# A change to a kernel

A Trainium2 kernel in Tile. Each change is traced through the code before it is run; then its result is given, and at the end why.

## The inputs

From the reference program:

~~~python
D_MODEL = 2048
BATCH = 1
SEQ = 256
DEPTH = 2
GRID_W = 64
CTX_LEN = 256
N_EVEN = (DEPTH + 1) // 2
N_ODD = DEPTH // 2
EPS = 1e-6
HY_WIDTH = D_MODEL // 2
HY_ORDER = 2
HY_SHORT = 3
HY_BANDS = 16
HY_EMB = 2 * HY_BANDS + 1
HY_FFN = 64
HY_TARGET = 1e-2
HY_FAST_PCT = 0.3
HY_SLOW_PCT = 1.5
S5_WIDTH = D_MODEL // 2
S5_GROUP = 16
S5_GROUPS = S5_WIDTH // S5_GROUP
S5_STATE = 64
S5_DT_MIN = 1e-3
S5_DT_MAX = 1e-1
EVEN_IN = (HY_ORDER + 2) * HY_WIDTH + 2 * S5_WIDTH
EVEN_MIX = HY_WIDTH + S5_WIDTH
DA_HEAD = 64
DA_HEADS = D_MODEL // (2 * DA_HEAD)
DA_QK = DA_HEADS * 2 * DA_HEAD
DA_V = DA_HEADS * 2 * DA_HEAD
ODD_IN = 2 * DA_QK + 2 * DA_V
Q_BLOCK = 128
ROPE_BASE = 10000.0
kernel_name = 'hybrid_hyena_s5_diffattn_dit'
~~~

The reference program's inputs, by name, type and shape:

~~~text
x: float32 [1, 256, 2048]
c: float32 [1, 2048]
ctx: float32 [1, 256, 2048]
c_ctx: float32 [2048]
mod_w: float32 [2, 2048, 6144]
mod_b: float32 [2, 6144]
norm_w: float32 [2, 2048]
ev_in_w: float32 [1, 2048, 6144]
ev_out_w: float32 [1, 2048, 2048]
hy_conv_w: float32 [1, 3, 3072]
hy_conv_b: float32 [1, 3072]
hy_w1: float32 [1, 33, 64]
hy_b1: float32 [1, 64]
hy_w2: float32 [1, 64, 64]
hy_b2: float32 [1, 64]
hy_w3: float32 [1, 64, 4096]
hy_b3: float32 [1, 4096]
hy_freq: float32 [1, 2, 64]
hy_skip: float32 [1, 2, 1024]
s5_a_re: float32 [1, 2, 64, 64]
s5_a_im: float32 [1, 2, 64, 64]
s5_log_dt: float32 [1, 2, 64]
s5_b_re: float32 [1, 2, 64, 64, 16]
s5_b_im: float32 [1, 2, 64, 64, 16]
s5_c_re: float32 [1, 2, 64, 16, 64]
s5_c_im: float32 [1, 2, 64, 16, 64]
s5_d: float32 [1, 1024]
s5_glu_w: float32 [1, 1024, 1024]
s5_glu_b: float32 [1, 1024]
od_in_w: float32 [1, 2048, 8192]
od_out_w: float32 [1, 2048, 2048]
da_q_norm: float32 [1, 64]
da_k_norm: float32 [1, 64]
da_lq1: float32 [1, 64]
da_lk1: float32 [1, 64]
da_lq2: float32 [1, 64]
da_lk2: float32 [1, 64]
da_subln: float32 [1, 128]
~~~

## The kernel

This version passes the check below. Parts that the changes do not touch are left out, as marked.

~~~python
import math
from contextlib import ExitStack, nullcontext
import numpy as np
import concourse.bass as bass
import concourse.tile as tile
from concourse import mybir
from concourse._compat import with_exitstack
F32 = mybir.dt.float32
F32R = mybir.dt.float32r
I32 = mybir.dt.int32
AF = mybir.ActivationFunctionType
ALU = mybir.AluOpType
MULT, ADD, SUB = ALU.mult, ALU.add, ALU.subtract
D = 2048
N = 256
EPS = 1e-6
LAM_INIT = 0.8 - 0.6 * math.exp(-0.3)
INV2PI = 0.15915494309189535
PI_A, PI_B, PI_C = 6.28125, 1.9350051879882812e-3, 3.0199159819567528e-7
LOG2E = 1.4426950408889634
LN2A, LN2B = 0.693359375, -2.12194440054690583e-4
MAGIC = 12582912.0
PI_LO = 3.1415925
def split12(x):
    x = np.asarray(x, np.float64)
    m, e = np.frexp(x)
    hi = np.ldexp(np.rint(m * 4096.0), e - 12)
    return np.stack([hi, x - hi], axis=1).astype(np.float32)
def constants():
# ... lines 30 to 51 left out
    for h, p in enumerate((pos // 64, pos % 64)):
        a = p.astype(np.float32)[:, None] * fr[None, :]
        for q in range(2):
            s = slice(h * 32 + q * 16, h * 32 + q * 16 + 16)
            cos[:, s] = np.cos(a)
            sin[:, s] = np.sin(a) * (1 if q else -1)
# ... lines 58 to 60 left out
    return {
        "pick": pick,
        "ident": np.eye(128, dtype=np.float32),
        "dft": np.ascontiguousarray(dft, np.float32),
        "idft": np.ascontiguousarray(idft, np.float32),
# ... lines 66 to 69 left out
class K:
    def __init__(self, tc, pool, psum):
        self.tc, self.nc, self.pools, self.psum, self.n = tc, tc.nc, [pool], psum, 0
    def t(self, shape, tag, dt=F32, bufs=1):
        self.n += 1
        return self.pools[-1].tile(list(shape), dt, name=f"{tag}_{self.n}", tag=tag, bufs=bufs)
    def m(self, shape, tag, dt=F32, bufs=1):
        self.n += 1
        return self.pools[0].tile(list(shape), dt, name=f"{tag}_{self.n}", tag=tag, bufs=bufs)
    def e(self, shape, tag, dt=F32, bufs=1):
        self.n += 1
        return self.pools[1].tile(list(shape), dt, name=f"{tag}_{self.n}", tag=tag, bufs=bufs)
    def bank(self, tag, shape=(128, 512)):
        self.n += 1
        return self.psum.tile(list(shape), F32, name=f"ps_{tag}_{self.n}", tag=tag,
                              bufs=2)
def mm3(nc, out, lhs, rhs, start, stop):
    (lh, ll), (rh, rl) = lhs, rhs
    nc.tensor.matmul(out, lh, rh, start=start, stop=False)
    nc.tensor.matmul(out, lh, rl, start=False, stop=False)
    nc.tensor.matmul(out, ll, rh, start=False, stop=stop)
def reduce_angle(k, x, shape, tag):
    v = k.nc.vector
    n = k.t(shape, tag + "_n")
    v.tensor_scalar(n, x, INV2PI, MAGIC, op0=MULT, op1=ADD)
    v.tensor_scalar(n, n, MAGIC, None, op0=SUB)
    for c in (PI_A, PI_B, PI_C):
        v.scalar_tensor_tensor(x, n, -c, x, op0=MULT, op1=ADD)
    v.tensor_scalar(x, x, PI_LO, -PI_LO, op0=ALU.min, op1=ALU.max)
def horner(v, o, x, cs):
    v.tensor_scalar(o, x, cs[-1], 1.0, op0=MULT, op1=ADD)
    for c in cs[-2::-1]:
        v.tensor_tensor(o, o, x, op=MULT)
        v.tensor_scalar(o, o, c, 1.0, op0=MULT, op1=ADD)
# ... lines 104 to 116 left out
def rsqrt(k, x, shape, tag):
    v = k.nc.vector
    y, t = k.t(shape, tag + "y", bufs=2), k.t(shape, tag + "t", bufs=2)
    k.nc.scalar.activation(t, x, AF.Sqrt)
    v.reciprocal(y, t)
    v.tensor_tensor(t, y, y, op=MULT)
    v.tensor_tensor(t, t, x, op=MULT)
    v.tensor_scalar(t, t, -0.5, 1.5, op0=MULT, op1=ADD)
    v.tensor_tensor(y, y, t, op=MULT)
    return y
def pair(k, src, shape, th, tl, bufs, pool=None):
    f = pool or k.t
    hi = f(shape, th, F32R, bufs)
    lo = f(shape, tl, F32R, bufs)
    k.nc.scalar.copy(hi, src)
    k.nc.vector.tensor_tensor(lo, src, hi.bitcast(F32), op=SUB)
    return hi, lo
def weights(k, src, shape, first=True):
    with k.tc.high_priority() if first else nullcontext():
        raw = k.m(shape, "raw", bufs=RAW)
        k.nc.sync.dma_start(raw, src)
        return pair(k, raw, shape, "whi", "wlo", SPL, k.m)
RAW, SPL = 3, 3
STEPS_E, STEPS_H, HF = 1, 1, 2
GW = 2
E0 = 4
CUTS = (16, 24, 32, 36, 37)
SU0 = 0
BLOCKS, AHEAD = (512, 512, 512, 512), 2
def s5_params(k, A, ident, P, LS, bscr, cscr):
    nc = k.nc
    v = nc.vector
    S = [128, 64]
# ... lines 150 to 157 left out
    for i in range(2):
        src = araw[:, i][:, None, :].to_broadcast([128, 2, 64])
        v.tensor_scalar(o[:, i].rearrange("q (u p) -> q u p", u=2), src, dt, None, op0=MULT)
        v.tensor_copy(o[:, 2 + i].rearrange("q (u p) -> q u p", u=2), src)
    b = k.bank("wk")
    for i in range(4):
        nc.tensor.transpose(b[:, i * 128:(i + 1) * 128], o[:, i], ident)
    PT = k.t([128, 4, 64], "s5pt")
    bv = b.rearrange("q (i a h c) -> q i a h c", i=4, a=16, h=2)
# ... lines 167 to 191 left out
    L = k.t([128, 2, 9, 64], "s5L")
# ... lines 193 to 215 left out
    def powers(o0, n, a):
        xr, xi = L[:, 0, 1:1 + n], L[:, 1, 1:1 + n]
        yr, yi = (L[:, r, a][:, None, :].to_broadcast([128, n, 64]) for r in range(2))
        zr, zi, w = L[:, 0, o0:o0 + n], L[:, 1, o0:o0 + n], u1[:, :n]
        v.tensor_tensor(zr, xr, yr, op=MULT)
        v.tensor_tensor(w, xi, yi, op=MULT)
        v.tensor_tensor(zr, zr, w, op=SUB)
        v.tensor_tensor(zi, xr, yi, op=MULT)
        v.tensor_tensor(w, xi, yr, op=MULT)
        v.tensor_tensor(zi, zi, w, op=ADD)
# ... lines 226 to 229 left out
    for n in range(9):
        v.tensor_copy(P[:, :, 0, :, 8 - n], Lg[:, :, n, 0])
        v.tensor_copy(P[:, :, 1, :, n], Lg[:, :, n, 1])
    v.tensor_copy(LS[:, 0], L[:, 0, 8][:, None, :].to_broadcast([128, 2, 64]))
    v.tensor_copy(LS[:, 1, 0], L[:, 1, 8])
    v.tensor_scalar(LS[:, 1, 1], L[:, 1, 8], -1.0, None, op0=MULT)
    for r, nm in enumerate(("s5_c_re", "s5_c_im")):
        CT = k.t([128, 16, 64], "s5C", bufs=2)
        Cn = k.t([128, 16, 2, 64], "s5n")
        nc.scalar.dma_start(Cn[:, :, 0], A[nm][0].rearrange("d (e g) c p -> (g c) (d e) p", e=8))
        nc.scalar.copy(Cn[:, :, 1], Cn[:, :, 0])
        for q4 in range(4):
            b = k.bank("wk")
            for j in range(4):
                nc.tensor.transpose(b[:, j * 128:(j + 1) * 128], Cn[:, q4 * 4 + j].rearrange("q u p -> q (u p)"), ident)
            bv = b.rearrange("q (j h c) -> q j h c", j=4, h=2)
            for h in range(2):
                e = nc.scalar.copy if (q4 + h) % 2 else v.tensor_copy
                e(CT[64 * h:64 * h + 64, q4 * 4:q4 * 4 + 4], bv[64 * h:64 * h + 64, :, h])
        nc.sync.dma_start(cscr[:, r * 1024:r * 1024 + 1024], CT.rearrange("p a c -> p (a c)"))
    BT = []
    for r, nm in enumerate(("s5_b_re", "s5_b_im")):
        BT.append(k.t([128, 64, 16], "s5C", bufs=2))
        Bn = k.t([128, 2, 1024], "s5n")
        nc.scalar.dma_start(Bn[:, 0], A[nm][0].rearrange("d g p c -> (d g) (p c)"))
        nc.scalar.copy(Bn[:, 1], Bn[:, 0])
        for c4 in range(4):
            b = k.bank("wk")
            for j in range(4):
                nc.tensor.transpose(b[:, j * 128:(j + 1) * 128],
                                    Bn.rearrange("q u (p c) -> q (u p) c", c=16)[:, :, c4 * 4 + j], ident)
            bv = b.rearrange("q (j a h c) -> q j a h c", j=4, a=16, h=2)
            for h in range(2):
                e = nc.scalar.copy if (c4 + h) % 2 else v.tensor_copy
                e(BT[r][64 * h:64 * h + 64, :, c4 * 4:c4 * 4 + 4].rearrange("q (a c) j -> q j a c", a=16),
                  bv[64 * h:64 * h + 64, :, :, h])
    w = k.t([128, 2, 64, 16], "s5n")
    frb, fib = (f[:, :, None].to_broadcast([128, 64, 16]) for f in (fr, fi))
    v.tensor_tensor(w[:, 0], BT[1], fib, op=MULT)
    v.tensor_tensor(w[:, 1], BT[0], fib, op=MULT)
    v.tensor_tensor(BT[0], BT[0], frb, op=MULT)
    v.tensor_tensor(BT[1], BT[1], frb, op=MULT)
    v.tensor_tensor(BT[0], BT[0], w[:, 0], op=SUB)
    v.tensor_tensor(BT[1], BT[1], w[:, 1], op=ADD)
    for r in range(2):
        nc.sync.dma_start(bscr[:, r * 1024:r * 1024 + 1024], BT[r].rearrange("p a c -> p (a c)"))
def s5_load(k, scr, ct, tag="s5b"):
    x = k.t([128, 2, 2, 4, 16], tag, bufs=2)
    k.nc.sync.dma_start(x.rearrange("p r d g c -> p (r d) (g c)"),
                        scr.rearrange("p (x e y) -> p x e y", x=4, e=8)[:, :, ct])
    return x
def s5_load_u(k, uscr, ct):
    U = k.t([128, 8, 64], "s5U", bufs=2)
    b = uscr[ct * 128:ct * 128 + 128]
    k.nc.sync.dma_start(U, bass.AP(tensor=b.tensor, offset=b.offset, ap=[[64, 128], [16 * 512, 8], [1, 64]]))
    return U
def cprod(k, zr, zi, xr, xi, yr, yi, shape, negate):
    v = k.nc.vector
    t = k.t(shape, "s5t", bufs=2)
    v.tensor_tensor(zr, xr, yr, op=MULT)
    v.tensor_tensor(t, xi, yi, op=MULT)
    v.tensor_tensor(zr, zr, t, op=SUB)
    t = k.t(shape, "s5t", bufs=2)
    v.tensor_tensor(zi, xr, yi, op=MULT)
    v.tensor_tensor(t, xi, yr, op=MULT)
    if negate:
        v.scalar_tensor_tensor(zi, zi, -1.0, t, op0=MULT, op1=SUB)
    else:
        v.tensor_tensor(zi, zi, t, op=ADD)
def s5_state_in(k, P, bscr, uscr, ct, hc, W, ident):
    nc = k.nc
    v = nc.vector
    g0 = ct * 4
    B, U = s5_load(k, bscr, ct), s5_load_u(k, uscr, ct)
    for d in range(2):
        H = k.t([128, 2, 4, 16, 8], "s5HG", bufs=4)
        s0 = 1 - d
        Pr, Pi = (P[:, r, d, g0:g0 + 4, s0:s0 + 8][:, :, None, :].to_broadcast([128, 4, 16, 8]) for r in range(2))
        Br, Bi = (B[:, r, d][:, :, :, None].to_broadcast([128, 4, 16, 8]) for r in range(2))
        cprod(k, H[:, 0], H[:, 1], Br, Bi, Pr, Pi, [128, 4, 16, 8], False)
        HT = k.t([128, 2, 4, 128], "s5T", bufs=2)
        for r in range(2):
            b = k.bank("tp")
            for j in range(4):
                nc.tensor.transpose(b[:, j * 128:(j + 1) * 128], H[:, r, j].rearrange("p a b -> p (a b)"), ident)
            (nc.vector.tensor_copy if r else nc.scalar.copy)(HT[:, r].rearrange("p a b -> p (a b)"), b)
        wb = k.bank("wk", [128, 2, 4, 64])
        for r in range(2):
            for j in range(4):
                for h in range(2):
                    nc.tensor.matmul(wb[64 * h:64 * h + 64, r, j], HT[:, r, j, 64 * h:64 * h + 64], U[:, h * 4 + j],
                                     start=True, stop=True)
        for r in range(2):
            Wv = W[:, :, d, r, hc * 4:hc * 4 + 4].rearrange("p m g -> p g m")
            if d == 0:
                nc.scalar.copy(Wv[:, :, 1:65], wb[:, r])
            else:
                v.tensor_copy(Wv[:, :, 0:64], wb[:, r])
def s5_scan(k, LS, W, half, eng):
    Lh = k.t([128, 2, 2, 2, 16], "s5Lh")
    for a in range(2):
        for d in range(2):
            eng.tensor_copy(Lh[:, a, d], LS[:, a, :, d * 32 + half * 16:d * 32 + half * 16 + 16])
    def at(sf, sb, twice=False):
        b = W[:, sf]
        dims = ([[0, 2]] if twice else []) + [[(sb - sf) * 64 + 32, 2], [1, 32]]
        return bass.AP(tensor=b.tensor, offset=b.offset, ap=[list(b.ap[0])] + dims)
    eng.memset(W[:, 0, 0], 0.0)
    eng.memset(W[:, 32, 1], 0.0)
    def step(cf, cb, nf, nb):
        t = k.t([128, 2, 2, 32], "s5st", bufs=2)
        eng.tensor_tensor(t, Lh.rearrange("p a d r g -> p a d (r g)"), at(cf, cb, True), op=MULT)
        eng.tensor_tensor(t[:, 0], t[:, 0], at(nf, nb), op=ADD)
        b = t[:, 1]
        swapped = bass.AP(tensor=b.tensor, offset=b.offset + 16, ap=[list(b.ap[0]), [32, 2], [-16, 2], [1, 16]])
        eng.tensor_tensor(at(nf, nb).rearrange("p d (r g) -> p d r g", r=2),
                          t[:, 0].rearrange("p d (r g) -> p d r g", r=2), swapped, op=ADD)
    for j in range(32):
        step(j, 32 - j, j + 1, 31 - j)
    eng.tensor_copy(W[:, 64, 1], W[:, 0, 1])
    for j in range(31):
        step(32 + j, 64 - j, 33 + j, 63 - j)
def s5_out(k, P, bscr, cscr, uscr, td, ct, hc, W, ident):
    nc = k.nc
    v = nc.vector
    g0 = ct * 4
    B, C, U = s5_load(k, bscr, ct), s5_load(k, cscr, ct, "s5c"), s5_load_u(k, uscr, ct)
    Gs = []
    kb = k.bank("wk", [128, 2, 128])
    for d in range(2):
        G = k.t([128, 2, 4, 9, 16], "s5HG", bufs=4)
        Pr, Pi = (P[:, r, d, g0:g0 + 4][:, :, :, None].to_broadcast([128, 4, 9, 16]) for r in range(2))
        Cr, Ci = (C[:, r, d][:, :, None, :].to_broadcast([128, 4, 9, 16]) for r in range(2))
        cprod(k, G[:, 0], G[:, 1], Cr, Ci, Pr, Pi, [128, 4, 9, 16], True)
        Gs.append(G)
        sl = slice(1 - d, 9 - d)
        Bd = k.t([128, 2, 4, 32], "s5Bd", bufs=1)
        nc.gpsimd.memset(Bd, 0.0)
        for h in range(2):
            v.tensor_copy(Bd[64 * h:64 * h + 64, :, :, 16 * h:16 * h + 16], B[64 * h:64 * h + 64, :, d])
        for r in range(2):
            for j in range(4):
                nc.tensor.matmul(kb[32 * j:32 * j + 32, d], Bd[:, r, j], G[:, r, j, sl], start=r == 0, stop=r == 1)
    ks = k.t([128, 15, 16], "s5ks", bufs=1)
    kv = kb.rearrange("q d (e c) -> q d e c", c=16)
    nc.scalar.copy(ks[:, 0:8], kv[:, 0])
    nc.scalar.copy(ks[:, 8:15], kv[:, 1, 1:8])
    v.tensor_tensor(ks[:, 7], ks[:, 7], kv[:, 1, 0], op=ADD)
    b = ks[:, 0]
    nc.sync.dma_start(td, bass.AP(tensor=b.tensor, offset=b.offset, ap=[list(b.ap[0]), [16, 8], [1, 128]]))
    T = k.t([128, 8, 128], "s5T", bufs=2)
    nc.sync.dma_start(T, bass.AP(tensor=td.tensor, offset=td.offset, ap=[[128, 128], [16 * 1024, 8], [1, 128]]))
    yb = k.bank("wk", [128, 4, 128])
    for j in range(4):
        for h in range(2):
            nc.tensor.matmul(yb[64 * h:64 * h + 64, j], U[:, h * 4 + j], T[:, j * 2 + h], start=True, stop=False)
        for d in range(2):
            for r in range(2):
                for h in range(2):
                    s = slice(64 * h, 64 * h + 64)
                    nc.tensor.matmul(yb[s, j], W[s, d:d + 64, d, r, hc * 4 + j], Gs[d][s, r, j, d:d + 8],
                                     start=False, stop=d == 1 and r == 1)
    ys = k.t([128, 8, 4, 16], "s5ys", bufs=1)
    nc.scalar.copy(ys, yb.rearrange("p j (r c) -> p r j c", c=16))
    ob = k.bank("tp", [128, 8, 64])
    for r in range(8):
        for h in range(2):
            s = slice(64 * h, 64 * h + 64)
            nc.tensor.matmul(ob[s, 7 - r], ys[s, r].rearrange("p a c -> p (a c)"), ident[s, s], start=True, stop=True)
    return ob
@with_exitstack
def hybrid_kernel(ctx: ExitStack, tc: tile.TileContext, A, out):
    nc = tc.nc
    v, act, pe, dma = nc.vector, nc.scalar, nc.tensor, nc.sync
    main = ctx.enter_context(tc.tile_pool(name="main", bufs=1))
    psum = ctx.enter_context(tc.tile_pool(name="psum", bufs=1, space=bass.MemoryType.PSUM))
    dram = ctx.enter_context(tc.tile_pool(name="dram", bufs=1, space=bass.MemoryType.DRAM))
    k = K(tc, main, psum)
    def phase(name):
        class Phase:
            def __enter__(s):
                s.p = tc.tile_pool(name=name, bufs=1)
                k.pools.append(s.p.__enter__())
            def __exit__(s, *a):
                k.pools.pop()
                return s.p.__exit__(*a)
        return Phase()
    uscr = dram.tile([1024, 8, 64], F32, name="uscr")
    bscr = dram.tile([128, 2048], F32, name="bscr")
    cscr = dram.tile([128, 2048], F32, name="cscr")
    kscr = dram.tile([2, 4, 128, 1024], F32, name="kscr")
    mscr = dram.tile([8, 128, 512], F32, name="mscr")
    x1scr = dram.tile([2, 4, 128, 512], F32, name="x1scr")
    gscr = dram.tile([8, 128, 512], F32, name="gscr")
    gates = dram.tile([2, 2, 2048], F32, name="gates")
    td = [dram.tile([128, 8, 128], F32, name=f"td{i}") for i in range(8)]
    ident = k.m([128, 128], "ident")
    act.dma_start(ident, A["ident"])
    pick = k.m([128, 2], "pick")
    act.dma_start(pick, A["pick"])
    ones = k.m([128, 1], "ones")
    v.memset(ones, 1.0)
    even = phase("even")
    even.__enter__()
    P = k.e([128, 2, 2, 32, 9], "s5P")
    LS = k.e([128, 2, 2, 64], "s5LS")
    invl1 = k.e([128, 2, 8], "invl1")
    def columns(name, rows):
        r = sum(n for _, n in rows)
        x = k.e([r, 128], "mrow")
        o = 0
        for src, n in rows:
            act.dma_start(x[o:o + n], src)
            o += n
        b = k.bank("tp")
        pe.transpose(b[:, :r], x, ident[:r, :r])
        c = k.m([128, r], name)
        v.tensor_copy(c, b[:, :r])
        return c
    def r128(ap):
        return ap.rearrange("(r p) -> r p", p=128)
    xa = [(A["ctx"][0], 0), (A["ctx"][0], 128), (A["x"][0], 0), (A["x"][0], 128)]
    def x_tiles():
        x = {}
        for n in range(4):
            for t, (src, r0) in enumerate(xa):
                x[t, n] = k.m([128, 512], "hlo", bufs=16)
                dma.dma_start(x[t, n], src[r0:r0 + 128, n * 512:n * 512 + 512])
        return x
    cc = columns("pk3", [(r128(A["c"][0]), 16), (r128(A["c_ctx"]), 16), (A["da_subln"], 1)])
    pk1 = columns("pk1", [(r128(A["mod_b"][0]), 48), (r128(A["mod_b"][1]), 48), (r128(A["norm_w"][0]), 16),
                          (r128(A["norm_w"][1]), 16)])
    cst = k.e([128, 16, 32], "cst")
    v.memset(cst, 0.0)
    for s in range(2):
        act.activation(cst[:, :, s], cc[:, 16 * s:16 * s + 16], AF.Silu)
    def modulation(layer, r, load, bank):
        b = k.bank(bank)
        for kk in range(16):
            w = load(A["mod_w"][layer][kk * 128:kk * 128 + 128, r * 2048:r * 2048 + 2048])
            for j in range(4):
                pe.matmul(b[32 * j:32 * j + 32], cst[:, kk], w(j), start=kk == 0, stop=kk == 15)
            yield
        m = k.e([128, 512], "mrow", bufs=1)
        if r == 2:
            gate_rows(layer, m, b)
            return
        act.copy(m, b)
        mods[layer, r] = (mod_scale if r else mod_columns)(layer, r, m)
    mods = {}
    def load_late(src):
        ts = []
        for j in range(2):
            w = k.e([128, 2, 512], "gw", bufs=GW)
            dma.dma_start(w, src[:, j * 1024:j * 1024 + 1024].rearrange("p (a b) -> p a b", a=2))
            ts.append(w)
        return lambda j: ts[j // 2][:, j % 2]
    def mod_columns(layer, r, m):
        b = k.bank("tp", [128, 4, 128])
        for q in range(4):
            pe.transpose(b[:, q], m[:, q * 128:q * 128 + 128], ident)
        o = k.m([128, 4, 4, 2], f"mod{layer}{r}", bufs=1)
        bias = pk1[:, layer * 48 + r * 16:layer * 48 + r * 16 + 16].rearrange("p (j q) -> p j q", j=4)
        v.tensor_tensor(o, b.rearrange("p q (j s) -> p j q s", j=4)[:, :, :, :2],
                        bias[:, :, :, None].to_broadcast([128, 4, 4, 2]), op=ADD)
        return o.rearrange("p j q s -> p (j q) s")
    def gate_rows(layer, g, b):
        v.memset(g, 0.0)
        bias = A["mod_b"][layer, 4096:6144].rearrange("(j c) -> j c", j=4)
        for s in range(2):
            dma.dma_start(g[s::32], bias)
        v.tensor_tensor(g, g, b, op=ADD)
        for s in range(2):
            dma.dma_start(gates[layer, s].rearrange("(j c) -> j c", j=4), g[s::32])
    def gate(layer, s, n, tag, bufs):
        g = k.t([128, 512], tag, bufs=bufs)
        r = gates[layer, s, n * 512:n * 512 + 512]
        dma.dma_start(g, bass.AP(tensor=r.tensor, offset=r.offset, ap=[[0, 128], [1, 512]]))
        return g
    def mod_scale(layer, r, m):
        sc = mod_columns(layer, r, m)
        nw = pk1[:, 96 + layer * 16:112 + layer * 16][:, :, None].to_broadcast([128, 16, 2])
        v.scalar_tensor_tensor(sc, sc, 1.0, nw, op0=ADD, op1=MULT)
        return sc
    def normalise(ssq, n):
        rs = k.m([128, n], f"rs{n}", bufs=2)
        v.tensor_reduce(rs, ssq, axis=mybir.AxisListType.X, op=ADD)
        v.tensor_scalar(rs, rs, 1.0 / D, EPS, op0=MULT, op1=ADD)
        return rsqrt(k, rs, [128, n], f"rsq{n}")
    def hidden_tile(xn, d, sc, sh, bufs):
        b = k.bank("tp")
        for t in range(4):
            pe.transpose(b[:, t * 128:t * 128 + 128], xn[t, d // 4][:, d % 4 * 128:d % 4 * 128 + 128], ident)
        hf = k.t([128, 512], "hf", bufs=bufs)
        hi = k.m([128, 512], "hhi", F32R, 16)
        lo = k.m([128, 512], "hlo", F32R, 16)
        v.tensor_scalar(hf[:, :256], b[:, :256], sc[:, 1:2], sh[:, 1:2], op0=MULT, op1=ADD)
        act.activation(hf[:, 256:], b[:, 256:], AF.Identity, scale=sc[:, 0:1], bias=sh[:, 0:1])
        act.copy(hi, hf)
        v.tensor_tensor(lo, hf, hi.bitcast(F32), op=SUB)
        return hi, lo
    def halves(src, f, tag):
        x = f([128, 2, 256], tag, F32R, 16)
        act.copy(x[:, 0], src)
        v.tensor_tensor(x[:, 1], src, x[:, 0].bitcast(F32), op=SUB)
        return x[:, 0], x[:, 1]
    def mixed(src):
        hi, lo = pair(k, src, [128, 512], "hhi", "hlo", 16, k.m)
        return [(hi[:, s * 256:s * 256 + 256], lo[:, s * 256:s * 256 + 256]) for s in range(2)]
    def hidden_half(xn, d, sc, sh, s):
        b = k.bank("tp")
        for t in range(2):
            pe.transpose(b[:, t * 128:t * 128 + 128], xn[2 * s + t, d // 4][:, d % 4 * 128:d % 4 * 128 + 128], ident)
        hf = k.t([128, 256], "hf", bufs=2)
        act.activation(hf, b[:, :256], AF.Identity, scale=sc[:, 1 - s:2 - s], bias=sh[:, 1 - s:2 - s])
        return halves(hf, k.e, "h1") if s else halves(hf, k.m, "hhi")
    def cols128(W, col, nk):
        def piece(o):
            return weights(k, W[o * 1024:o * 1024 + 1024, col:col + 128].rearrange("(a p) m -> p a m", p=128), [128, 8, 128])
        for o in range(nk // 8):
            hi, lo = piece(o)
            for a in range(8):
                yield o * 8 + a, hi[:, a], lo[:, a]
    def project(W, col, h, lo_tok=0, n_tok=512, steps=0):
        b = k.bank("acc")
        nk = len(h)
        for kk, hi, lo in cols128(W, col, nk):
            s = slice(lo_tok, lo_tok + n_tok)
            mm3(nc, b[:, :n_tok], (hi, lo), (h[kk][0][:, s], h[kk][1][:, s]), kk == 0, kk == nk - 1)
            if kk % (nk // 2) == 0:
                fill(steps)
        return b
    def rows(W, col, h, toks, bs, k0, k1):
        for o in range(k0, k1, 2):
            hi, lo = weights(k, W[o * 128:o * 128 + 256, col:col + 512].rearrange("(a p) m -> p a m", p=128), [128, 2, 512])
            for b, t in zip(bs, toks):
                for a in range(2):
                    s = slice(t % 2 * 128, t % 2 * 128 + 128)
                    hh, hl = h[o + a][t // 2]
                    mm3(nc, b, (hh[:, s], hl[:, s]), (hi[:, a], lo[:, a]), o + a == 0, o + a == len(h) - 1)
    def project_rows(W, col, h, toks, done):
        bs = [k.bank("acc" if i < 2 else "aux") for i in range(len(toks))]
        rows(W, col, h, toks, bs, 0, len(h))
        for b, t in zip(bs, toks):
            done(t, b)
    def run(g):
        for _ in g:
            pass
    def late():
        for layer, r in ((0, 2), (1, 0), (1, 1), (1, 2)):
            yield from modulation(layer, r, load_late, "aux")
    rest = late()
    due = [0]
    def fill(n):
        due[0] += n
        while due[0] >= 1:
            due[0] -= 1
            next(rest, None)
# ... lines 588 to 592 left out
    spill = {u: dram.tile([128, 512], F32, name=f"spill_{u[0]}{u[1]}") for u in units}
    def conv(m, b, pt):
        b = b.rearrange("p (s t) -> p s t", s=2)
        w0, w1, w2 = (pk2[:, a * 24 + m:a * 24 + m + 1] for a in range(3))
        act.activation(pt, b, AF.Identity, scale=w1, bias=pk2[:, 72 + m:73 + m])
        v.scalar_tensor_tensor(pt[:, :, 1:], b[:, :, :255], w0, pt[:, :, 1:], op0=MULT, op1=ADD)
        v.scalar_tensor_tensor(pt[:, :, :255], b[:, :, 1:], w2, pt[:, :, :255], op0=MULT, op1=ADD)
    def unit(kind, i, steps):
        b = project(W_in, {"sg": 5120, "hg": 3072, "hp": 0}[kind] + i * 128, h, steps=steps)
        with tc.high_priority():
            o = k.e([128, 512], "out", bufs=2)
            if kind == "hp":
                conv(i, b, o.rearrange("p (s t) -> p s t", s=2))
            else:
                act.activation(o, b, AF.Silu)
            dma.dma_start(spill[kind, i], o)
    with phase("start"):
        sm = k.t([64, 4], "hysm")
        for i, ap in enumerate((A["hy_b1"][0], A["hy_freq"][0][0], A["hy_b2"][0], A["hy_freq"][0][1])):
            act.dma_start(sm[:, i:i + 1], ap.rearrange("(p o) -> p o", o=1))
        ft = k.t([33, 256], "hyz")
        w1 = k.t([33, 64], "hyw1")
# ... lines 615 to 621 left out
        for i, w in enumerate((w1, w2)):
            b = k.bank("wk")
            pe.matmul(b[:64, :256], w, prev, start=True, stop=True)
            z = k.t([64, 256], "hyz")
            v.tensor_scalar(z, b[:64, :256], sm[:, 2 * i:2 * i + 1], sm[:, 2 * i + 1:2 * i + 2], op0=ADD, op1=MULT)
# ... lines 627 to 633 left out
        blocks, todo, tiles = [], [], {}
# ... lines 635 to 644 left out
        def ensure(mb):
            while todo and sum(w for _, w in tiles.values()) * 4 * 128 < mb * 1048576:
                c0, r, kk, n, w = todo.pop()
                two = n * w == 1024
                t = k.e([128, n, w], "gw", bufs=GW) if two else k.m([128, n, w], "hhi", bufs=16)
                src = A["mod_w"][0][kk * 128:kk * 128 + n * 128, r * 2048 + c0:r * 2048 + c0 + w]
                dma.dma_start(t, src.rearrange("(a p) m -> p a m", p=128))
                for i in range(n):
                    tiles[c0, r, kk + i] = t[:, i], w
# ... lines 654 to 664 left out
        def vectors(c0, w, r):
# ... lines 666 to 673 left out
            m = k.e([128, 512], "mrow", bufs=1)
            act.copy(m[:, :w], b[:, :w])
            nd = w // 128
            b = k.bank("tp", [128, 4, 2])
            for q in range(nd):
                pe.matmul(b[:, q], m[:, q * 128:q * 128 + 128], pick, start=True, stop=True)
            o = k.t([128, 4, 2], f"mc{r}", bufs=2)[:, :nd]
            bias = pk1[:, r * 16 + c0 // 128:r * 16 + c0 // 128 + nd]
            v.tensor_tensor(o, b[:, :nd], bias[:, :, None].to_broadcast([128, nd, 2]), op=ADD)
            return o
        def hidden_block(c0, w):
            d0, nd = c0 // 128, w // 128
            sc, sh = (vectors(c0, w, r) for r in (1, 0))
            nw = pk1[:, 96 + d0:96 + d0 + nd][:, :, None].to_broadcast([128, nd, 2])
            v.scalar_tensor_tensor(sc, sc, 1.0, nw, op0=ADD, op1=MULT)
            ensure((c0 + w) / 64 + AHEAD)
            for d in range(nd):
                h.append(hidden_tile(x, d0 + d, sc[:, d], sh[:, d], HF))
        def s5_inputs(c0, w, first, last):
            nd, nu = w // 128, 1024 // w
            for c in range(0, 8, nu):
                src = W_in[c0:c0 + w, 4096 + c * 128:4096 + (c + nu) * 128]
                hi, lo = weights(k, src.rearrange("(a p) m -> p a m", p=128), [128, nd, nu * 128], c0 > SU0)
                for z in range(nu):
                    ct = c + z
                    b = k.bank("acc")
                    for a in range(nd):
                        ms = slice(z * 128, z * 128 + 128)
                        mm3(nc, b, (hi[:, a, ms], lo[:, a, ms]), h[c0 // 128 + a], a == 0, a == nd - 1)
                    if first:
                        act.copy(su[ct], b)
                    elif not last:
                        v.tensor_tensor(su[ct], su[ct], b, op=ADD)
                    else:
                        u = k.t([128, 8, 64], "hf", bufs=HF)
                        v.tensor_tensor(u, su[ct].rearrange("p (c s) -> p s c", s=8), b.rearrange("p (c s) -> p s c", s=8), op=ADD)
                        dma.dma_start(uscr[ct * 128:ct * 128 + 128], u)
                    yield
        su_steps = iter(())
# ... lines 713 to 717 left out
        for q in range(4):
            dq = k.t([128, 2, 256], "decay")
            act.dma_start(dq, A["decay"][:, :, q * 256:q * 256 + 256].rearrange("e p c -> p e c"))
            for i in range(2):
                w3 = k.t([65, 2, 256], "hyw3", bufs=2)
                c0 = i * 2048 + q * 256
                w3a = A["hy_w3"][0].rearrange("f (i d c) -> f i d c", i=2, d=2)[:, i, :, q * 256:q * 256 + 256]
                act.dma_start(w3[:64], w3a)
                act.dma_start(w3[64:65], A["hy_b3"].rearrange("o (i d c) -> o i d c", i=2, d=2)[:, i, :, q * 256:q * 256 + 256])
                w3h, w3l = pair(k, w3, [65, 2, 256], "hyw3h", "hyw3l", 1)
                hf = k.t([128, 2, 2, 256], "s5C", bufs=2)
                for e in range(2):
                    b = k.bank("wk", [128, 2, 256])
                    es = slice(e * 128, e * 128 + 128)
                    mm3(nc, b, (h2h[:, es], h2l[:, es]), (w3h, w3l), True, True)
                    v.tensor_tensor(hf[:, e], b, dq[:, e][:, None, :].to_broadcast([128, 2, 256]), op=MULT)
                v.memset(hf[0:1, 0, 1], 0.0)
                s, d = (k.t([128, 2, 256], n, bufs=1) for n in ("hys", "hyd"))
                v.tensor_tensor(s, hf[:, :, 0], hf[:, :, 1], op=ADD)
                v.tensor_tensor(d, hf[:, :, 0], hf[:, :, 1], op=SUB)
                act.activation(hf, hf, AF.Abs)
                v.tensor_tensor(hf[:, 0], hf[:, 0], hf[:, 1], op=ADD)
                v.tensor_tensor(hf[:, 0, 0], hf[:, 0, 0], hf[:, 0, 1], op=ADD)
                l1 = k.bank("wk")
                for c in range(2):
                    pe.matmul(l1[:, c:c + 1], hf[:, 0, 0, c * 128:c * 128 + 128], ones, start=True, stop=True)
                v.reciprocal(invl1[:, i, q * 2:q * 2 + 2], l1[:, :2])
                Kt = k.t([128, 4, 256], "s5L", bufs=1)
                for part, src in enumerate((s, d)):
                    sh, sl = pair(k, src, [128, 2, 256], "hysh", "hysl", 2)
                    b = k.bank("wk", [128, 2, 256])
                    for z in range(2):
                        for e in range(2):
                            f = part * 2 + e if z == 0 or e == part else 4 + part
                            mm3(nc, b[:, z], (dft[:, f, 0], dft[:, f, 1]), (sh[:, e], sl[:, e]), e == 0, e == 1)
                    act.copy(Kt[:, 2 * part:2 * part + 2], b)
                dma.dma_start(kscr[i, q], Kt.rearrange("p f c -> p (f c)"))
        s5_params(k, A, ident, P, LS, bscr, cscr)
        pk2 = columns("pk2", [(A["hy_conv_w"][0].rearrange("j (r p) -> (j r) p", p=128), 72),
                              (r128(A["hy_conv_b"][0]), 24),
                              (A["hy_skip"][0].rearrange("i (r p) -> (i r) p", p=128), 16),
                              (r128(A["s5_d"][0]), 8), (r128(A["s5_glu_b"][0]), 8)])
    with phase("s5"):
        def s5_first(half):
            W = k.t([128, 65, 2, 2, 16], "s5W", bufs=2)
            for hc in range(4):
                s5_state_in(k, P, bscr, uscr, half * 4 + hc, hc, W, ident)
            return W
        def s5_second(half, W):
            s5_scan(k, LS, W, half, v)
            for hc in range(4):
                ct = half * 4 + hc
                ob = s5_out(k, P, bscr, cscr, uscr, td[ct], ct, hc, W, ident)
                y = k.t([128, 8, 64], "s5y", bufs=1)
                dma.dma_start(y, uscr[ct * 128:ct * 128 + 128])
                v.scalar_tensor_tensor(y, y, pk2[:, 112 + ct:113 + ct], ob, op0=MULT, op1=ADD)
                g = k.t([128, 512], "s5ys", bufs=1)
                act.activation(g.rearrange("p (c s) -> p s c", s=8), y, AF.Gelu_apprx_tanh)
                dma.dma_start(gscr[ct], g)
        Ws = [s5_first(half) for half in range(2)]
        for half in range(2):
            s5_second(half, Ws[half])
        for u in units[:CUTS[0]]:
            unit(*u, STEPS_E)
    with phase("hyena"):
        dft = k.t([128, 4, 2, 128], "dft", F32R)
        nc.gpsimd.dma_start(dft, A["dft"][:, :4])
        inv = k.t([128, 4, 2, 256], "idft", F32R)
        nc.gpsimd.dma_start(inv, A["idft"])
        for q in range(4):
            parts = {}
            for j in range(3):
                for c in range(2):
                    pt = k.t([128, 2, 256], "part", bufs=7)
                    dma.dma_start(pt.rearrange("p s t -> p (s t)"), spill["hp", j * 8 + q * 2 + c])
                    parts[j, c] = pt
            u = [parts[0, c] for c in range(2)]
            for i in range(2):
                Kt = k.t([128, 4, 256], "hyK", bufs=2)
                dma.dma_start(Kt.rearrange("p f c -> p (f c)"), kscr[i, q])
                ut = []
                for e in range(2):
                    b = k.bank("tp", [128, 2, 2, 128])
                    for s in range(2):
                        for c in range(2):
                            pe.transpose(b[:, s, c], u[c][:, s, e::2], ident)
                    ut.append(pair(k, b.rearrange("p s c m -> p (s c m)"), [128, 512], "uh", "ul", 2))
                U = k.t([128, 4, 2, 256], "hyU")
                for part in range(2):
                    bs = []
                    for e in range(2):
                        b = k.bank("wk")
                        mm3(nc, b, (dft[:, part * 2 + e, 0], dft[:, part * 2 + e, 1]), ut[e], True, True)
                        bs.append(b.rearrange("p (s c) -> p s c", s=2))
                    ev = k.t([128, 2, 256], "hyt", bufs=3)
                    act.copy(ev, bs[0])
                    v.tensor_tensor(U[:, 2 * part], ev, bs[1], op=ADD)
                    if part == 0:
                        v.tensor_tensor(U[:, 1], ev, bs[1], op=SUB)
                    else:
                        v.tensor_tensor(U[:, 3], bs[1], ev, op=SUB)
                ys = []
                for r in range(2):
                    for p in range(2):
                        Ka = Kt[:, p if r == 0 else 2 + p][:, None, :].to_broadcast([128, 2, 256])
                        Kb = Kt[:, 2 + p if r == 0 else p][:, None, :].to_broadcast([128, 2, 256])
                        y, t = k.t([128, 2, 256], "hyt", bufs=3), k.t([128, 2, 256], "hyt", bufs=3)
                        v.tensor_tensor(y, U[:, p], Ka, op=MULT)
                        v.tensor_tensor(t, U[:, 2 + p], Kb, op=MULT)
                        v.tensor_tensor(y, y, t, op=SUB if r == 0 else ADD)
                        ys.append(pair(k, y, [128, 2, 256], "yh", "yl", 4))
                nu = []
                for c in range(2):
                    ob = k.bank("wk", [128, 2, 256])
                    for s in range(2):
                        for f in range(4):
                            cs = slice(c * 128, c * 128 + 128)
                            mm3(nc, ob[:, s], (ys[f][0][:, s, cs], ys[f][1][:, s, cs]), (inv[:, f, 0], inv[:, f, 1]), f == 0, f == 3)
                    ct = q * 2 + c
                    sk = pk2[:, 96 + i * 8 + ct:97 + i * 8 + ct]
                    y = k.t([128, 2, 256], "hyy", bufs=4)
                    act.activation(y, u[c], AF.Copy, scale=sk)
                    v.scalar_tensor_tensor(y, ob, invl1[:, i, ct:ct + 1], y, op0=MULT, op1=ADD)
                    v.tensor_tensor(y, y, parts[i + 1, c], op=MULT)
                    nu.append(y)
# ... lines 843 to 853 left out
        for ct in range(8):
# ... lines 855 to 862 left out
        for ct in range(8):
# ... lines 864 to 866 left out
        for ct in range(8):
# ... lines 868 to 879 left out
    for i, nm in enumerate(("da_lq1", "da_lq2", "da_lk1", "da_lk2")):
        act.dma_start(lq[:, i], bass.AP(tensor=A[nm].tensor, offset=A[nm].offset, ap=[[0, 128], [1, 64]]))
    v.tensor_tensor(lq[:, 0:2], lq[:, 0:2], lq[:, 2:4], op=MULT)
    ls, le, nlam = k.e([128, 2], "ls"), k.e([128, 2], "le"), k.e([128, 1], "nlam")
# ... lines 884 to 890 left out
    for i, nm in enumerate(("da_q_norm", "da_k_norm")):
        act.dma_start(nw[:, i], bass.AP(tensor=A[nm].tensor, offset=A[nm].offset, ap=[[0, 128], [1, 64]]))
    v.tensor_scalar(nw[:, 0], nw[:, 0], 0.125, None, op0=MULT)
    rope = k.e([128, 2, 2, 64], "rope")
    act.dma_start(rope, A["rope"].rearrange("a t p j -> p a t j"))
    tab = k.e([128, 2, 2, 2, 64], "tab")
    for i in range(2):
        w = nw[:, i]
        v.tensor_tensor(tab[:, i, 0], rope[:, 0], w[:, None, :].to_broadcast([128, 2, 64]), op=MULT)
        for z in range(2):
            ws = w.rearrange("p (h z j) -> p h z j", h=2, z=2)[:, :, 1 - z][:, None].to_broadcast([128, 2, 2, 16])
            v.tensor_tensor(tab[:, i, 1].rearrange("p t (h z j) -> p t h z j", h=2, z=2)[:, :, :, z],
                            rope[:, 1].rearrange("p t (h z j) -> p t h z j", h=2, z=2)[:, :, :, z], ws, op=MULT)
    def heads(i, tl, b, dst, t0):
        with tc.high_priority():
# ... lines 906 to 911 left out
            x = k.e([128, 8, 64], "qx", bufs=2)
            v.tensor_tensor(x, b.rearrange("p (h j) -> p h j", h=8), r[:, :, None].to_broadcast([128, 8, 64]), op=MULT)
        y = k.e([128, 8, 64], "qy", bufs=2)
        if tl is None:
            v.tensor_tensor(y, x, nw[:, i][:, None, :].to_broadcast([128, 8, 64]), op=MULT)
        else:
            v.tensor_tensor(y, x, tab[:, i, 0, tl][:, None, :].to_broadcast([128, 8, 64]), op=MULT)
            z = sq.rearrange("p (h j) -> p h j", h=8)
            z4, x4 = (a.rearrange("p h (a z j) -> p (h a) z j", a=2, z=2) for a in (z, x))
            s4 = tab[:, i, 1, tl].rearrange("p (a z j) -> p a z j", a=2, z=2)
            for e in range(2):
                v.tensor_tensor(z.rearrange("p h (a z j) -> p h a z j", a=2, z=2)[:, :, :, e],
                                x.rearrange("p h (a z j) -> p h a z j", a=2, z=2)[:, :, :, 1 - e],
                                s4[:, :, e][:, None].to_broadcast([128, 8, 2, 16]), op=MULT)
            v.tensor_tensor(y, y, z, op=ADD)
        tb = k.bank("tp", [128, 4, 128])
        yf = y.rearrange("p h j -> p (h j)")
        for c in range(4):
            pe.transpose(tb[:, c], yf[:, c * 128:c * 128 + 128], ident)
        hi, lo = (x[:, :, t0:t0 + 128] for x in dst)
        act.copy(hi, tb)
        v.tensor_tensor(lo, tb, hi.bitcast(F32), op=SUB)
    with phase("mix"):
# ... lines 935 to 966 left out
    with phase("attention"):
        hl = [x[1] for x in h]
        om = []
        for c in range(4):
# ... lines 971 to 974 left out
            project_rows(W_in, 2048 + c * 512, h, range(4), lambda t, b: heads(1, None if t < 2 else t - 2, b, kT, t * 128))
            project_rows(W_in, 4096 + c * 512, h, range(4), lambda t, b: act.copy(vt[:, t], b))
            for hd in range(4):
                b = project(W_in, 6144 + (c * 4 + hd) * 128, hl, 0, 256)
# ... lines 979 to 981 left out
                for qt in range(2):
# ... lines 983 to 985 left out
                    for m in range(2):
                        s = slice(64 * m, 64 * m + 64)
                        b = k.bank("wk")
                        mm3(nc, b, [x[s, hd, qt * 128:qt * 128 + 128] for x in qT], [x[s, hd] for x in kT], True, True)
                        v.tensor_reduce(mx[:, m:m + 1], b, axis=mybir.AxisListType.X, op=ALU.max, negate=True)
                        p = k.t([128, 512], "prob", bufs=4)
                        act.activation(p, b, AF.Exp, bias=mx[:, m:m + 1], accum_out=z[:, m:m + 1])
# ... lines 993 to 996 left out
                    v.scalar_tensor_tensor(ps[0], ps[1], z[:, 1:2], ps[0], op0=MULT, op1=ADD)
                    tb = k.bank("tp", [128, 4, 128])
                    for t in range(4):
                        pe.transpose(tb[:, t], ps[0][:, t * 128:t * 128 + 128], ident)
                    act.copy(wT[:, :, qt * 128:qt * 128 + 128], tb)
                ob = k.bank("tp")
                for qt in range(2):
                    qs = slice(qt * 128, qt * 128 + 128)
                    b = k.bank("wk")
                    for t in range(4):
                        pe.matmul(b[:, :128], wT[:, t, qs], vt[:, t, hd * 128:hd * 128 + 128], start=t == 0, stop=t == 3)
# ... lines 1008 to 1012 left out
                    v.tensor_scalar(o2, b[:, :128], r, None, op0=MULT)
                    pe.transpose(ob[:, qs], o2, ident)
                o = k.t([128, 256], "og", bufs=2)
                v.scalar_tensor_tensor(o, ob[:, :256], sw, gt, op0=MULT, op1=MULT)
                om.append([None, halves(o, k.m, "hlo")])
        def residual(n, t, b):
            g, xt = gate(1, 0, n, "prob", 4), k.t([128, 512], "prob", bufs=4)
            dma.dma_start(xt, x1scr[t - 2, n])
            v.tensor_tensor(g, b, g, op=MULT)
            v.tensor_tensor(g, g, xt, op=ADD)
            dma.dma_start(out[0, t * 128 - 256:t * 128 - 128, n * 512:n * 512 + 512], g)
# ... lines 1024 to 1033 left out
_INS = ["x", "c", "ctx", "c_ctx", "mod_w", "mod_b", "norm_w", "ev_in_w", "ev_out_w", "hy_conv_w", "hy_conv_b",
# ... lines 1035 to 1037 left out
def build(nc, inputs):
    arrays, aps = {}, {}
    for name, a in list(inputs.items()) + list(constants().items()):
        a = np.ascontiguousarray(a)
        arrays[f"in_{name}_dram"] = a
        aps[name] = nc.dram_tensor(f"in_{name}_dram", a.shape, mybir.dt.from_np(a.dtype), kind="ExternalInput").ap()
    out = nc.dram_tensor("out_0_dram", (1, N, D), F32, kind="ExternalOutput").ap()
    with tile.TileContext(nc) as tc:
        hybrid_kernel(tc, aps, out)
    return arrays
def kernel(**inputs):
    import concourse.bacc as bacc
    from concourse.bass_utils import run_bass_kernel_spmd
    nc = bacc.Bacc("TRN2", target_bir_lowering=False, num_devices=1)
    arrays = build(nc, {n: inputs[n] for n in _INS})
    r = run_bass_kernel_spmd(nc, [arrays], core_ids=[0])
    return r.results[0]["out_0_dram"]
~~~

## The check

Each version is built for the chip and then run in the instruction-level simulator with its race detector on. The run must end, and the outputs must be finite and agree with the reference within bounds. A version can fail by a data race, a semaphore race, a deadlock, NaN or inf, wrong values, a read of memory that it has not written, or a refusal by the build. The simulator fills memory that was never written with NaN and refuses most reads of bytes that still belong to an earlier tile. Tile gives a tile its slot at its first write; tiles of one tag take their slots in the order in which the code first writes them, while other ready work may be reordered; a deadlock over slots is found when the kernel is built. The race detector takes semaphore waits and drains, with what follows from them, as order. Queue order serves between TensorE's matmuls and transposes, except in the row-tile case below; on another engine it does not order a compute instruction's write after an earlier compute instruction's read, whatever the distance. It also counts as data races, when nothing orders them, two engines on one PSUM bank and 32-partition quadrant, reads included; two matmuls from different row tiles of one tiling mode into one bank and quadrant; and two Pool instructions in which different Q7 cores both read or both write the same 16 partitions, the cores being counted from each operand's start partition. A wait on an engine's compute instruction covers its earlier compute instructions. Most reads of SBUF or PSUM bytes last written under another tensor's name are refused, padding included.

## Change 1, to the kernel above

~~~diff
--- before.py
+++ after.py
@@ -303,8 +303,7 @@
     B, U = s5_load(k, bscr, ct), s5_load_u(k, uscr, ct)
     for d in range(2):
         H = k.t([128, 2, 4, 16, 8], "s5HG", bufs=4)
-        s0 = 1 - d
-        Pr, Pi = (P[:, r, d, g0:g0 + 4, s0:s0 + 8][:, :, None, :].to_broadcast([128, 4, 16, 8]) for r in range(2))
+        Pr, Pi = (P[:, r, d, g0:g0 + 4, d:d + 8][:, :, None, :].to_broadcast([128, 4, 16, 8]) for r in range(2))
         Br, Bi = (B[:, r, d][:, :, :, None].to_broadcast([128, 4, 16, 8]) for r in range(2))
         cprod(k, H[:, 0], H[:, 1], Br, Bi, Pr, Pi, [128, 4, 16, 8], False)
         HT = k.t([128, 2, 4, 128], "s5T", bufs=2)
@@ -349,7 +348,7 @@
     eng.tensor_copy(W[:, 64, 1], W[:, 0, 1])
     for j in range(31):
         step(32 + j, 64 - j, 33 + j, 63 - j)
-def s5_out(k, P, bscr, cscr, uscr, td, ct, hc, W, ident):
+def s5_out(k, P, bscr, cscr, uscr, td, yscr, ct, hc, W, ident):
     nc = k.nc
     v = nc.vector
     g0 = ct * 4
@@ -357,46 +356,45 @@
     Gs = []
     kb = k.bank("wk", [128, 2, 128])
     for d in range(2):
-        G = k.t([128, 2, 4, 9, 16], "s5HG", bufs=4)
-        Pr, Pi = (P[:, r, d, g0:g0 + 4][:, :, :, None].to_broadcast([128, 4, 9, 16]) for r in range(2))
-        Cr, Ci = (C[:, r, d][:, :, None, :].to_broadcast([128, 4, 9, 16]) for r in range(2))
-        cprod(k, G[:, 0], G[:, 1], Cr, Ci, Pr, Pi, [128, 4, 9, 16], True)
+        G = k.t([128, 2, 4, 16, 8], "s5HG", bufs=4)
+        Pr, Pi = (P[:, r, d, g0:g0 + 4, 1 - d:9 - d][:, :, None, :].to_broadcast([128, 4, 16, 8]) for r in range(2))
+        Cr, Ci = (C[:, r, d][:, :, :, None].to_broadcast([128, 4, 16, 8]) for r in range(2))
+        cprod(k, G[:, 0], G[:, 1], Cr, Ci, Pr, Pi, [128, 4, 16, 8], True)
         Gs.append(G)
-        sl = slice(1 - d, 9 - d)
         Bd = k.t([128, 2, 4, 32], "s5Bd", bufs=1)
         nc.gpsimd.memset(Bd, 0.0)
         for h in range(2):
             v.tensor_copy(Bd[64 * h:64 * h + 64, :, :, 16 * h:16 * h + 16], B[64 * h:64 * h + 64, :, d])
         for r in range(2):
             for j in range(4):
-                nc.tensor.matmul(kb[32 * j:32 * j + 32, d], Bd[:, r, j], G[:, r, j, sl], start=r == 0, stop=r == 1)
+                nc.tensor.matmul(kb[32 * j:32 * j + 32, d], Bd[:, r, j], G[:, r, j], start=r == 0, stop=r == 1)
     ks = k.t([128, 15, 16], "s5ks", bufs=1)
-    kv = kb.rearrange("q d (e c) -> q d e c", c=16)
+    kv = kb.rearrange("q d (c e) -> q d e c", c=16)
     nc.scalar.copy(ks[:, 0:8], kv[:, 0])
     nc.scalar.copy(ks[:, 8:15], kv[:, 1, 1:8])
     v.tensor_tensor(ks[:, 7], ks[:, 7], kv[:, 1, 0], op=ADD)
     b = ks[:, 0]
     nc.sync.dma_start(td, bass.AP(tensor=b.tensor, offset=b.offset, ap=[list(b.ap[0]), [16, 8], [1, 128]]))
+    To = k.t([128, 8, 128], "s5T", bufs=2)
+    nc.sync.dma_start(To, bass.AP(tensor=td.tensor, offset=td.offset, ap=[[128, 128], [16 * 1024, 8], [1, 128]]))
     T = k.t([128, 8, 128], "s5T", bufs=2)
-    nc.sync.dma_start(T, bass.AP(tensor=td.tensor, offset=td.offset, ap=[[128, 128], [16 * 1024, 8], [1, 128]]))
-    yb = k.bank("wk", [128, 4, 128])
-    for j in range(4):
-        for h in range(2):
-            nc.tensor.matmul(yb[64 * h:64 * h + 64, j], U[:, h * 4 + j], T[:, j * 2 + h], start=True, stop=False)
-        for d in range(2):
-            for r in range(2):
-                for h in range(2):
-                    s = slice(64 * h, 64 * h + 64)
-                    nc.tensor.matmul(yb[s, j], W[s, d:d + 64, d, r, hc * 4 + j], Gs[d][s, r, j, d:d + 8],
+    nc.scalar.copy(T.rearrange("q g (c e) -> q g e c", c=16), To.rearrange("q g (e c) -> q g e c", c=16))
+    ys = k.t([128, 8, 64], "s5ys", bufs=1)
+    for h in range(2):
+        s = slice(64 * h, 64 * h + 64)
+        yb = k.bank("wk", [128, 4, 64])
+        for j in range(4):
+            nc.tensor.matmul(yb[:, j], T[:, j * 2 + h], U[:, h * 4 + j], start=True, stop=False)
+            for d in range(2):
+                for r in range(2):
+                    nc.tensor.matmul(yb[:, j], Gs[d][s, r, j].rearrange("q c e -> q (c e)"), W[s, d:d + 64, d, r, hc * 4 + j],
                                      start=False, stop=d == 1 and r == 1)
-    ys = k.t([128, 8, 4, 16], "s5ys", bufs=1)
-    nc.scalar.copy(ys, yb.rearrange("p j (r c) -> p r j c", c=16))
-    ob = k.bank("tp", [128, 8, 64])
-    for r in range(8):
-        for h in range(2):
-            s = slice(64 * h, 64 * h + 64)
-            nc.tensor.matmul(ob[s, 7 - r], ys[s, r].rearrange("p a c -> p (a c)"), ident[s, s], start=True, stop=True)
-    return ob
+        nc.scalar.copy(ys[:, h * 4:h * 4 + 4], yb)
+    nc.sync.dma_start(bass.AP(tensor=yscr.tensor, offset=yscr.offset, ap=[[64, 128], [16 * 512, 8], [1, 64]]), ys)
+    yt = k.t([128, 8, 64], "s5yt", bufs=1)
+    nc.sync.dma_start(yt, yscr)
+    b = yt[:, 7]
+    return bass.AP(tensor=b.tensor, offset=b.offset, ap=[list(b.ap[0]), [-64, 8], [1, 64]])
 @with_exitstack
 def hybrid_kernel(ctx: ExitStack, tc: tile.TileContext, A, out):
     nc = tc.nc
@@ -422,6 +420,7 @@
     x1scr = dram.tile([2, 4, 128, 512], F32, name="x1scr")
     gscr = dram.tile([8, 128, 512], F32, name="gscr")
     gates = dram.tile([2, 2, 2048], F32, name="gates")
+    yscr = [dram.tile([128, 8, 64], F32, name=f"yscr{i}") for i in range(8)]
     td = [dram.tile([128, 8, 128], F32, name=f"td{i}") for i in range(8)]
     ident = k.m([128, 128], "ident")
     act.dma_start(ident, A["ident"])
@@ -767,7 +766,7 @@
             s5_scan(k, LS, W, half, v)
             for hc in range(4):
                 ct = half * 4 + hc
-                ob = s5_out(k, P, bscr, cscr, uscr, td[ct], ct, hc, W, ident)
+                ob = s5_out(k, P, bscr, cscr, uscr, td[ct], yscr[ct], ct, hc, W, ident)
                 y = k.t([128, 8, 64], "s5y", bufs=1)
                 dma.dma_start(y, uscr[ct * 128:ct * 128 + 128])
                 v.scalar_tensor_tensor(y, y, pk2[:, 112 + ct:113 + ct], ob, op0=MULT, op1=ADD)
~~~

### Trace

1. The hunks, in order.
- `s5_state_in`: the slice of `P` for `H` moves from `1-d:9-d` to `d:d+8`.
- `s5_out`: new argument `yscr`.
- `G` (tag `s5HG`, 4 slots) becomes [128,2,4,16,8] from `P[..., 1-d:9-d]`; the `kb` matmul and `kv` use the (c e) layout.
- New `To` and an ACT copy into `T`, both tag `s5T`, 2 slots.
- `yb` becomes one `wk` tile [128,4,64] per `h`, with matmul operands swapped; `ys` becomes [128,8,64].
- The `ob` matmuls on `tp` go; `ys` goes to `yscr`, back into `yt` (new tag `s5yt`), and is returned as a reversed AP.
- Eight DRAM tiles `yscr`, passed at the call.

2. Do the powers still match? `P[:, :, 0, :, 8 - n]` and `P[:, :, 1, :, n]` hold power n of λ. Old `H`: d=0 slots 1..8 give powers 7..0, d=1 slots 0..7 give 0..7. New `H`: d=0 slots 0..7 give 8..1, d=1 slots 1..8 give 1..8. Every input to `W` gains one factor λ. The old state read-out `Gs[d][s, r, j, d:d + 8]` gave 8..1 and 1..8; the new `G` gives 7..0 and 0..7, one factor fewer. `step` is a per-state complex multiply by `LS` plus an add, the seeds are `memset(..., 0.0)` and `W[:, 64, 1]` is a copy, so the scan is linear and λ commutes through it. The product C·state is unchanged up to rounding. The lines that build `L` and `Lg` are partly left out; the printed `powers` forms complex products. Highest slot read is 8 of 9.

3. Is `ks` the same? The old `sl = slice(1 - d, 9 - d)` picks the powers that the new `G` holds. Column of `kb[:, d]` is now c·8+e, and `"q d (c e) -> q d e c"` with c=16 reads it so: e=3, c=5 reads column 43, written from `G[:, r, j][5, 3]`. `ks[:, 0:8]`, `ks[:, 8:15]` and the add at 7 receive the former values, so `td` and `To` equal the old `td` and `T`.

4. The copy into `T`. Output steps are g 128, e 1, c 8; input steps are g 128, e 16, c 1. Both have three free dims inside a 1024-element row, SBUF to SBUF, fp32. All 8·8·16 = 1024 elements of `T` are written once before any matmul reads them.

5. Can `s5T` deadlock? All `HT` tiles are written in `s5_first`, earlier in code. At ct=0 `To` and `T` take the two slots once the last `HT` matmuls finish. At ct=1 `To` takes the slot freed by the copy of ct=0, and `T` the slot freed by the eight `T` matmuls of ct=0, which need nothing of ct=1. Never more than two are needed at once, through ct=7.

6. Shapes of the new matmuls. `lhsT = T[:, j*2+h]` is [128, 128 (c e)], `rhs = U[:, h*4+j]` is [128, 64]; output [128, 64] fits `yb[:, j]`. `Gs[d][s, r, j]` is [64, 128 (c e)] and `W[s, d:d+64, d, r, hc*4+j]` is [64, 64] with step 64 elements, slots up to 64 of 65. Both start at partition 64h and the output at partition 0; the Trainium skill, "TensorE: Matmul & The Clock Gate", requires the row position to follow the operands' start and the column position the output's start, at 0/32/64/96, which holds. The operand pairs are the old ones transposed, with the column order (c e) in both `T` and `G`.

7. Written-bits. In one `yb`, j=0 runs `start=True` and four accumulations on columns 0..63; only then does j=1 start on columns 64..127. The Trainium skill, "PSUM — Partial Sum Buffer", states that a starting matmul clears bits, not data, over the bank, and that matmuls complete in program order. Group j−1 is finished when j clears, and its data stays. The 128-partition start sets the bits in all four quadrants for the adds that follow.

8. Row tiles in one bank? The output now spans all four quadrants for both `h`, so one shared bank would collide. `yb = k.bank("wk", [128, 4, 64])` stands inside the `h` loop: each `h` has its own tile, padded to a bank, holding only the 64-row tile at 64h. The `T` matmul uses the full 128-row mode, a different tiling mode from the 64-row ones, so the check's rule on row tiles of one mode is not met by that pair.

9. Bank reuse, `wk` with 2 slots. ct=0: `kb` in A, `yb`(h=0) in B, `yb`(h=1) in A after the readers of `kb` finish. ct=1: `kb` in B, `yb`(0) in A, where row tile 64 wrote last. A is released only after `nc.scalar.copy(ys[:, 4:8], yb)`, which waited on those matmuls, so a semaphore chain separates row tile 64 from row tile 0. `T` depends on `kb`'s readers through `ks`, `td` and `To`, so `kb` is free before `yb`(1) can start.

10. `s5ys`, one slot, shared with `g`. `ys`(ct) is filled by two copies (0:4, 4:8) and freed by the DMA to `yscr`; `g`(ct) follows from `yt` and `y`. `ys`(ct+1) waits for the DMA of `g`(ct) while both `wk` slots may be held, but `g`(ct) needs no `wk` slot. `yt`(ct+1) waits for the `scalar_tensor_tensor` of ct. No cycle forms.

11. The DRAM round trip. The address is 64·(8c+e) + 8192·g + m = 512·(16g+c) + 64e + m, that is `yscr[16g+c, e, m]`. The maximum is 8128+57344+63 = 65535, the last element, and each is named once, so `yt` reads only written bytes. Each ct has its own `yscr`. The Trainium skill, "DMA: Bandwidth & Descriptors", warns that a shared queue does not order two DMAs. The write AP is built on `tensor=yscr.tensor` and covers the whole tile, so Tile records a read-after-write and waits on completion. About 64 descriptors per engine is far below the limit.

12. The returned AP. Group g = 4h+j gives partition 64h+16j+c, as in the old `ob[s, ...]` with columns (a c). Old: `ob[., 7-r]` held e=r. New: offset 448, step −64, so index 0 reads e=7 at 448 and index 7 reads e=0 at 0, inside the partition's row. The mapping is equal. The second input of `scalar_tensor_tensor` is now SBUF; `y`, `yt` and the `pk2` scalar all start at partition 0, so no quadrant mismatch arises.

13. Space. `s5HG` falls from 2·4·9·16·4 = 4608 to 4096 bytes per slot, −2048 over four slots; `s5yt` adds 8·64·4 = 2048; `s5T` stays 4096 and `s5ys` 2048. Net change is zero. Removing `ob` drops only waits on `tp`, `ys` and `ident` that served those matmuls; `ys` is now held by its DMA.

14. Weighing. Values, layouts, slots and space all close. The riskiest new access is the 64-row matmul into a 128-partition `yb`, closed by `yb = k.bank("wk", [128, 4, 64])` inside the `h` loop; next is the read of `yscr`, closed by the full-cover write on the same tensor. The version is expected to pass.

Verdict before the run: it passes the check (chance of passing: 85 in 100).

### Result

The version passed the check.

## Why change 1 passed

A near version failed with a data race:

~~~text
PsumBankConflict: PSUM bank conflict (core 0): PE WRITE(ps_wk_753_3377) and the earlier PE WRITE(ps_wk_753_3377) both use PSUM bank 2, partitions 0-31, and nothing orders them: the earlier instruction is PE instruction #2321 and engine PE is only synchronized with PE instructions through #2282. PSUM collision: two Tensor Engine matmuls from different row tiles (stationary operands at SBUF partitions 0 and 64, tiling mode 64x128) write the same PSUM bank quadrant (partitions 0-127 and 0-127) without ordering. The PE array runs different row tiles of one tiling mode concurrently; on trn2 this is NRT error 1004 (PSUM_COLLISION) at 4 or more fp32 columns per matmul and silently wrong sums at 1-2 [cut]
~~~

From that version to this one:

~~~diff
--- before.py
+++ after.py
@@ -380,16 +380,15 @@
     T = k.t([128, 8, 128], "s5T", bufs=2)
     nc.scalar.copy(T.rearrange("q g (c e) -> q g e c", c=16), To.rearrange("q g (e c) -> q g e c", c=16))
-    yb = k.bank("wk", [128, 8, 64])
+    ys = k.t([128, 8, 64], "s5ys", bufs=1)
     for h in range(2):
         s = slice(64 * h, 64 * h + 64)
+        yb = k.bank("wk", [128, 4, 64])
         for j in range(4):
-            g = h * 4 + j
-            nc.tensor.matmul(yb[:, g], T[:, j * 2 + h], U[:, g], start=True, stop=False)
+            nc.tensor.matmul(yb[:, j], T[:, j * 2 + h], U[:, h * 4 + j], start=True, stop=False)
             for d in range(2):
                 for r in range(2):
-                    nc.tensor.matmul(yb[:, g], Gs[d][s, r, j].rearrange("q c e -> q (c e)"), W[s, d:d + 64, d, r, hc * 4 + j],
+                    nc.tensor.matmul(yb[:, j], Gs[d][s, r, j].rearrange("q c e -> q (c e)"), W[s, d:d + 64, d, r, hc * 4 + j],
                                      start=False, stop=d == 1 and r == 1)
-    ys = k.t([128, 8, 64], "s5ys", bufs=1)
-    nc.scalar.copy(ys, yb)
+        nc.scalar.copy(ys[:, h * 4:h * 4 + 4], yb)
     nc.sync.dma_start(bass.AP(tensor=yscr.tensor, offset=yscr.offset, ap=[[64, 128], [16 * 512, 8], [1, 64]]), ys)
     yt = k.t([128, 8, 64], "s5yt", bufs=1)
~~~

The place most open to breakage is the new state read-out in `s5_out`. After the operand swap, the stationary operand `Gs[d][s, r, j]` starts at SBUF partition 0 for h=0 and 64 for h=1, while the output covers all 128 partitions for both. In the kernel before the change the two halves wrote `yb[s, j]`, that is different quadrants.

The deciding rule stands in the message and in the check: matmuls from different row tiles of one tiling mode must not write one bank and quadrant without ordering, and queue order does not serve.

The near version had a single `yb = k.bank("wk", [128, 8, 64])`, 8·64·4 = 2048 bytes, one bank, written by both halves with nothing between them but TensorE queue order. Its message names one tile, `ps_wk_753_3377`, on both sides, stationary operands at partitions 0 and 64, mode 64x128 and outputs on partitions 0-127. That fits the `Gs[d][s, r, j]` matmuls of h=0 and h=1, whose shared tile is what the diff splits; at 64 fp32 columns per matmul, the message puts it at error 1004 on trn2.

This version moves `yb = k.bank("wk", [128, 4, 64])` inside the `h` loop, so each row tile has its own tile and bank. A bank passes to the other row tile only after `nc.scalar.copy(ys[:, h * 4:h * 4 + 4], yb)`, which waits on the matmuls. A run on the chip: not run.

The trace in hindsight. Step 8 decided it: it named the collision that one shared bank would cause and closed it with the allocation inside the `h` loop; step 9 covered reuse of the bank through the ACT copy. Step 13 is false in one count: it missed tag `s5t` in `cprod`, which falls from 4·9·16·4 = 2304 to 2048 bytes per slot, so the net change is −512 bytes over its two slots, not zero; the conclusion that the space fits stands. Step 2 rested partly on the left-out lines that build `L` and `Lg`; step 11 assumed that Tile tracks the hand-built AP on `yscr.tensor`; the bank letters in step 9 were an assumed assignment. The pass settles, for the simulator, the ordering of the `yscr` round trip and the mix of 128-row and 64-row matmuls in one `yb`, and, for the build, the slots of `s5T` and `s5ys`.

To carry over. When a change swaps the operands of a matmul whose contraction covers 64 partitions, check where the stationary operand starts and which quadrants the output now covers; matmuls from different row tiles of one tiling mode that write the same bank and quadrants need separate PSUM tiles, or a wait or an explicit drain between them.
